# A change to a kernel

A Trainium2 kernel in raw Bass. Each change is traced through the code before it is run; then its result is given, and at the end why.

## The inputs

From the reference program:

~~~python
D_MODEL = 1024
BATCH = 1
SEQ = 256
DEPTH = 2
A_HEADS = 4
A_KEY_DIM = 128
A_VAL_DIM = 128
A_KEY_WIDTH = A_HEADS * A_KEY_DIM
A_WIDTH = A_HEADS * A_VAL_DIM
HGRN_CHUNK = 64
B_WIDTH = D_MODEL - A_WIDTH
B_BLOCKS = 8
B_BLOCK_DIM = B_WIDTH // B_BLOCKS
B_CONV = 4
RG_C = 8.0
C_HEADS = 16
C_HEAD_DIM = D_MODEL // C_HEADS
Q_BLOCK = 128
D_FF = 2816
FFN_CONV = 3
EPS = 1e-6
N_EVEN = (DEPTH + 1) // 2
N_ODD = DEPTH // 2
EVEN_SIZES = (A_KEY_WIDTH, A_KEY_WIDTH, A_WIDTH, A_WIDTH, B_WIDTH, B_WIDTH)
EVEN_IN = sum(EVEN_SIZES)
ODD_SIZES = (D_MODEL, D_MODEL, D_MODEL, C_HEADS)
ODD_IN = sum(ODD_SIZES)
N_MIXERS = 2
N_EVEN_2 = (DEPTH + 1) // 2
N_ODD_2 = DEPTH // 2
MLA_HEADS = 16
QK_NOPE = 64
QK_ROPE = 32
V_DIM = 64
Q_LORA = 384
KV_LORA = 256
MLA_IN = Q_LORA + KV_LORA + QK_ROPE
ROPE_THETA = 10000.0
NEG_INF = -1e30
S5_GROUP = 16
S5_GROUPS = D_MODEL // S5_GROUP
S5_STATE = 64
DT_MIN = 0.001
DT_MAX = 0.1
N_EXPERTS = 8
TOP_K = 2
D_FF_EXPERT = 3584
def setup_inputs(seed=0):
    out = dict(first_inputs(seed))
    for name, value in second_inputs(seed + 1).items():
        if name != "x":
            out[name + "_2"] = value
    return out
def setup_inputs(seed=0):
    import zlib
    import numpy as np
    out = dict(_drawn_inputs(seed))
    spreads = {}
    factors = {'hgrn_lb_logits': 4.924,
     'rg_ba': 8.0,
     'rg_bx': 8.0,
     'ffn_conv_b': 3.364,
     'mix_norm_2': 2.893,
     'mla_q_norm_2': 8.0,
     'mla_kv_norm_2': 5.224,
     's5_lambda_re_2': 64.0,
     's5_lambda_im_2': 26.824,
     's5_log_dt_2': 39.2,
     's5_b_re_2': 59.384,
     's5_b_im_2': 50.248,
     's5_c_re_2': 29.936,
     's5_c_im_2': 51.24,
     'ffn_norm_2': 3.825}
    for name, (base, spread) in spreads.items():
        noise = np.random.default_rng([zlib.crc32(name.encode()), seed]).standard_normal(out[name].shape)
        drawn = base * np.exp(spread * noise) if base else spread * noise
        out[name] = __import__('jax').numpy.asarray(drawn.astype(out[name].dtype))
    for name, factor in factors.items():
        out[name] = (out[name] * factor).astype(out[name].dtype)
    return out
~~~

## The kernel

This version passes the check below. Parts that the changes do not touch are left out, as marked.

~~~python
from contextlib import ExitStack
import numpy as np
import concourse.bass as bass
from concourse import mybir
P = 128
T = 256
D = 1024
KD = D // P
HEADS = 16
HD = D // HEADS
ROPE = 32
EPS = 1e-6
# ... lines 13 to 36 left out
CAP = 88
# ... lines 38 to 44 left out
TURN_B = float(np.float32(np.floor((2 * np.pi - TURN_A) * 2.0**21) / 2.0**21))
TURN_C = float(np.float32(2 * np.pi - TURN_A - TURN_B))
INV_TURN = float(np.float32(1 / (2 * np.pi)))
# ... lines 48 to 130 left out
def build_program(nc, a):
    ctx = ExitStack()
    with ctx:
# ... lines 134 to 156 left out
        tiny = sb("tiny", [P, 24, 8])
        idx = sb("idx", [P, 2, 8], mybir.dt.uint32)
        col = sb("col", [P, 32])
        crowded = sb("crowded", [P, 1], mybir.dt.int32)
        pos_i = sb("pos_i", [1, T], mybir.dt.int32)
        rows_in = nc.dram_tensor("rows_in", (EXPERTS * T, D), F32, kind="Internal").ap()
        rows_out = nc.dram_tensor("rows_out", ((EXPERTS + 2) * CAP, D), F32, kind="Internal").ap()
# ... lines 164 to 168 left out
        before = cst[:, CST["before"]:CST["before"] + P]
# ... lines 170 to 194 left out
        def y_sum(d):
            return ps[:, d // 5, d % 5 * CAP:d % 5 * CAP + CAP]
        def pair(f, k):
            return ps[:, 4 + f % 2 * 2 + k, 0:T]
        def gate_up(f, k):
            return ps[:, 4 + f % 2, k * CAP:(k + 1) * CAP]
# ... lines 201 to 229 left out
        act_own, dve_own = sem("act_own"), sem("dve_own")
# ... lines 231 to 310 left out
        xg = part(12, 3)[:, 0:KD * CAP].rearrange("p (a n) -> p a n", a=KD)
        first_picks = [part(i)[:, 0:2 * CAP].rearrange("p (g n) -> p g n", g=2) for i in (22, 23)]
        ye = part(18, 4)[0:CAP]
        weighted = part(17)[:, 0:2 * CAP].rearrange("p (g n) -> p g n", g=2)
        place = part(23)[0:CAP]
        ysum = part(26, 3)[:, 0:KD * CAP].rearrange("p (a n) -> p a n", a=KD)
# ... lines 317 to 332 left out
        (LMAX, LD0, LD1, LD2, LSUM, LREC, LB, OML, SPA, SPE, SPL, SPM, SP4, SP8, LG0, LG1, MX0, MX1,
         IX0, IX1, CB0, CB1, GA, GB) = range(24)
        scale_of = {"fox": 1.0, "mla": float(np.float32((HD + ROPE) ** -0.5))}
# ... lines 336 to 349 left out
        xl = lead[0][0:CAP, 2 * D:3 * D]
# ... lines 351 to 353 left out
        no_rows = mixT[0:CAP, 0:4].rearrange("p a n -> p (a n)")
# ... lines 355 to 432 left out
        def _(pool):
# ... lines 434 to 438 left out
            for e in range(EXPERTS):
                pool.dma_start(rows_in[e * T:e * T + CAP, :], no_rows).then_inc(mo["scattered"], 16)
            for e in range(EXPERTS - 1, EXPERTS + 2):
                pool.dma_start(rows_out[e * CAP:(e + 1) * CAP, :], no_rows
# ... lines 443 to 451 left out
            def load(e):
                if e > 2:
                    pool.wait_ge(mo["loaded"], 16 * (e - 2))
                pool.dma_start(xl, rows_in[e * T:e * T + CAP, :]).then_inc(mo["loaded"], 16)
# ... lines 456 to 464 left out
            for e in range(EXPERTS - 1):
# ... lines 466 to 469 left out
                pool.dma_start(rows_out[e * CAP:(e + 1) * CAP, :], ye).then_inc(mo["ystored"], 16)
# ... lines 471 to 478 left out
        def _(act):
# ... lines 480 to 709 left out
            def s5_parameters(k):
# ... lines 711 to 718 left out
                act.activation(s5p[:, COS], s5p[:, ABS], ACT.Sin, scale=-1.0,
                               bias=float(np.pi / 2)).then_inc(s5["trig"], 1)
            def mla():
# ... lines 722 to 729 left out
                act.activation(cos, mag_, ACT.Sin, scale=-1.0, bias=float(np.pi / 2)
# ... lines 731 to 746 left out
            def s5_mixer():
# ... lines 748 to 755 left out
                def sincos(q):
# ... lines 757 to 761 left out
                    act.activation(scs[q % 2], scs[q % 2], ACT.Sin, scale=-TWO_PI_SAFE,
                                   bias=float(np.pi / 2)).then_inc(s5["sincos"], 1)
# ... lines 764 to 816 left out
            def experts_gathered():
                with act.Fori(0, EXPERTS * FE_TILES // 4) as i:
                    for j in range(4):
                        n = i * 4 + (FT0["moe"] + j)
                        act.wait_ge(up_ready, 2 * n + 2)
                        act.activation(gbuf[j][:, 0:CAP], gate_up(j, 0), ACT.Silu
                                       ).then_inc(gate_act, 1)
            def experts():
                act.wait_ge(mo["flag"], 1)
                with act.If(act.value_load(crowded[0:1, 0:1], min_val=0, max_val=1) == 1):
# ... lines 827 to 837 left out
                with act.Else():
# ... lines 839 to 841 left out
                    act.activation(ysum[:, 5:8], ps[:, 1, 0:3 * CAP].rearrange("p (a n) -> p a n", a=3),
# ... lines 843 to 845 left out
                    act.activation(ye[:, 512:1024], ps[0:CAP, 3, :], ACT.Copy
# ... lines 847 to 911 left out
        def _(pe):
# ... lines 913 to 946 left out
            def linear(phase, src, ready, first, some=None, ring=WORK, bank0=4):
                tiles, k = LINEAR[phase]
                per = UNIT_TILES if k == KD else tiles
                for i in some or range(tiles):
# ... lines 951 to 962 left out
                    if i % per == per - 1 or i == tiles - 1:
                        pe.wait_ge(tile_ready, n + 1)
                        pe.sem_inc(slot_free, 1)
# ... lines 966 to 976 left out
            def feed_forward(phase):
# ... lines 978 to 1026 left out
                pe.sem_inc(slot_free, 1)
            def dense_seven(phase):
# ... lines 1029 to 1097 left out
                pe.sem_inc(slot_free, 1)
            def hgrn_rglru():
                tiles = LINEAR["even_in"][0]
                def project(i):
# ... lines 1102 to 1115 left out
                    if i % UNIT_TILES == UNIT_TILES - 1 or i == tiles - 1:
                        pe.wait_ge(tile_ready, i + 1)
                        pe.sem_inc(slot_free, 1)
# ... lines 1119 to 1265 left out
            def values(phase, src, k, n0):
                units = len(phase_units(phase))
                for half in range(2):
# ... lines 1269 to 1277 left out
                    if units == 2 or half == 1:
                        pe.wait_ge(at["vtile"], n0 + 2 * half + 2)
                        pe.sem_inc(slot_free, 1)
# ... lines 1281 to 1341 left out
            def s5_mixer():
# ... lines 1343 to 1376 left out
                def glu(i, chunks):
# ... lines 1378 to 1389 left out
                    if chunks[-1] == KD - 1:
                        m.then_inc(tile_ready, 1)
                        if i % UNIT_TILES == UNIT_TILES - 1 or i == 2 * KD - 1:
                            pe.wait_ge(tile_ready, n + 1)
                            pe.sem_inc(slot_free, 1)
# ... lines 1395 to 1486 left out
            def experts_dense():
                pe.sem_inc(mo["gathered"], 2 * EXPERTS)
# ... lines 1489 to 1534 left out
                pe.sem_inc(acc_ready, KD)
# ... lines 1536 to 1541 left out
            def experts_gathered():
                def gather(e):
                    pe.wait_ge(mo["pick"], 2 * e + 2)
                    for b in range(2):
                        for k in range(4):
                            c = 4 * b + k
                            for g in range(2):
                                for s in range(0, P, STRIP):
                                    m = pe.matmul(ps[s:s + STRIP, 2 * e + b, k * CAP:(k + 1) * CAP],
# ... lines 1551 to 1554 left out
                def turn_rows(loads):
                    pe.wait_ge(mo["loaded"], loads)
                    for b in range(2):
                        for k in range(4):
                            for s in range(0, P, STRIP):
                                o = (4 * b + k) * P + s
                                m = pe.matmul(ps[s:s + STRIP, 2 + b, k * CAP:(k + 1) * CAP],
                                              xl[:, o:o + STRIP], ident[0:CAP, 0:CAP],
                                              start=True, stop=True, skip_group_check=True)
                        m.then_inc(mo["gathered"], 1)
                def turn_sums(copies, bank0=6):
                    pe.wait_ge(mo["yetaken"], copies)
                    for d in range(KD):
                        m = pe.transpose(ps[0:CAP, bank0 + d // 4, d % 4 * P:d % 4 * P + P],
# ... lines 1569 to 1571 left out
                def turn_place():
                    pe.wait_ge(mo["weighted"], 2)
                    for g in range(2):
                        m = pe.transpose(ps[0:CAP, 2, g * P:(g + 1) * P], weighted[:, g], ident)
# ... lines 1576 to 1596 left out
                def down(j, loads, hids):
# ... lines 1598 to 1603 left out
                    for d in range(KD):
                        for s in range(0, P, STRIP):
                            o = d * P + s
                            m = pe.matmul(y_sum(d)[s:s + STRIP], w[:, o:o + STRIP],
                                          hid[j][:, 0:CAP], start=False, stop=False,
# ... lines 1609 to 1657 left out
            def experts():
                pe.sem_inc(moe_free, RING)
# ... lines 1660 to 1663 left out
                with pe.If(pe.value_load(crowded[0:1, 0:1], min_val=0, max_val=1) == 0):
# ... lines 1665 to 1667 left out
            pe.sem_inc(slot_free, SLOTS)
# ... lines 1669 to 1704 left out
        def _(dve):
            own = Order(dve, dve_own)
# ... lines 1707 to 2173 left out
                    dve.wait_ge(s5["bu"], q + 1)
                    own.mark(dve.tensor_tensor(E, ur, sin_, ALU.mult))
                    own.mark(dve.tensor_tensor(B, ui, sin_, ALU.mult))
                    dve.wait_ge(s5["sincos"], 2 * q + 2)
                    own.mark(dve.tensor_tensor(C, ui, cos_, ALU.mult))
                    dve.tensor_tensor(A, ur, cos_, ALU.mult).then_inc(s5["rotated"], 1)
                    if q + 1 < KD:
                        if q:
                            dve.wait_ge(s5["state"], q)
                        turns(q + 1)
                    own.wait()
                    if q + 1 < KD:
                        phase(q + 1)
                    own.mark(dve.tensor_tensor(flat(C), flat(C), flat(E), ALU.subtract))
                    dve.wait_ge(s5["rotated"], q + 1)
                    own.mark(dve.tensor_tensor(flat(A), flat(A), flat(B), ALU.add))
                    own.wait()
                    for src, dst in ((A, B), (C, E)):
                        for j in range(4):
                            own.mark(dve.tensor_tensor_scan(
                                dst[:, j],
                                s5p[:, MAG2, 4 * q + j:4 * q + j + 1].to_broadcast([P, PAIRS]),
                                src[:, j], 0.0, ALU.mult, ALU.add))
                    if q:
                        skip(q - 1)
                    own.wait()
                    dve.tensor_tensor(flat(A), flat(B), flat(cos_), ALU.mult)
                    own.mark(dve.scalar_tensor_tensor(out=flat(C), in0=flat(E), scalar=-1.0,
                                                      in1=flat(sin_), op0=ALU.mult, op1=ALU.mult))
                    own.wait()
                    dve.scalar_tensor_tensor(out=flat(B), in0=flat(B), scalar=-1.0,
                                             in1=flat(sin_), op0=ALU.mult, op1=ALU.mult)
                    dve.scalar_tensor_tensor(out=flat(E), in0=flat(E), scalar=-1.0,
                                             in1=flat(cos_), op0=ALU.mult, op1=ALU.mult
                                             ).then_inc(s5["state"], 1)
                skip(KD - 1)
                dve.tensor_tensor(wr[:, :, :], wr[:, :, :], v("ffn_norm", 8, KD).rearrange(
                    "p (c o) -> p c o", o=1).to_broadcast([P, KD, EXPERTS]), ALU.mult
                    ).then_inc(rt["weights"], 1)
                dve.wait_ge(rt["weights"], 1)
                for c in range(KD):
                    dve.wait_ge(tile_taken, TILE0["s5_glu"] + 2 * c + 2)
                    step(dve.tensor_tensor(mixT[:, c], mixT[:, c], sq[:, c], ALU.mult))
                    dve.tensor_tensor(xT[:, c], xT[:, c], mixT[:, c], ALU.add).then_inc(x_ready, 1)
            def skip(q):
                dve.wait_ge(s5["y"], q + 1)
                dve.scalar_tensor_tensor(out=sq[:, q], in0=proj[:, q], scalar=v("s5_d", q),
                                         in1=ps[:, q % 2, 0:T], op0=ALU.mult, op1=ALU.add
                                         ).then_inc(s5["ysum"], 1)
            def router():
                dve.wait_ge(rt["logits"], 1)
                ix = tiny[:, IX0:IX0 + 2, :]
                lg = [col[:, 8 + 8 * g:16 + 8 * g] for g in range(2)]
                dve.tensor_copy(col[:, 8:24], ps[:, 2, 0:16]).then_inc(rt["sums"], 1)
                dve.wait_ge(rt["sums"], 1)
                for g in range(2):
                    own.mark(dve.max(tiny[:, MX0 + g, :], lg[g]))
                own.wait()
                for g in range(2):
                    own.mark(dve.max_index(idx[:, g, :], tiny[:, MX0 + g, :], lg[g]))
                own.wait()
                step(dve.tensor_copy(ix, idx[:, :, :]))
                for g in range(2):
                    own.mark(dve.tensor_scalar(tiny[:, LD0 + g, :], iota8, tiny[:, IX0 + g, 1:2], None,
                                               ALU.is_equal))
                own.wait()
                for g in range(2):
                    dve.scalar_tensor_tensor(out=sel[:, g], in0=iota8, scalar=tiny[:, IX0 + g, 0:1],
                                             in1=tiny[:, LD0 + g, :], op0=ALU.is_equal, op1=ALU.add
                                             ).then_inc(mo["sel"], 1)
                dve.wait_ge(rt["root"], 2)
                step(dve.reciprocal(col[:, 2:4], col[:, 0:2]))
                for g in range(2):
                    dve.tensor_scalar(tiny[:, GA, g:g + 1], tiny[:, MX0 + g, 1:2],
                                      tiny[:, MX0 + g, 0:1], col[:, 2 + g:3 + g], ALU.subtract,
                                      ALU.mult).then_inc(rt["diff"], 1)
                dve.wait_ge(mo["sel"], 2)
                dve.wait_ge(mo["pos"], 1)
                own.mark(dve.tensor_reduce(tiny[:, LMAX, 0:1], ps[:, 3, 16:24], AX.X, ALU.max))
                own.mark(dve.scalar_tensor_tensor(
# ... lines 2254 to 2260 stand in the diff
                picks(0)
                picks(1)
                dve.wait_ge(rt["exp"], 1)
                step(dve.tensor_scalar(tiny[:, GB, 0:2], tiny[:, GA, 0:2], 1.0, None, ALU.add))
                step(dve.reciprocal(tiny[:, GB, 0:2], tiny[:, GB, 0:2]))
                step(dve.tensor_tensor(tiny[:, GA, 0:2], tiny[:, GA, 0:2], tiny[:, GB, 0:2],
                                       ALU.mult))
                for g in range(2):
                    own.mark(dve.tensor_scalar(tiny[:, LG0 + g, :], iota8, tiny[:, IX0 + g, 0:1],
                                               tiny[:, GB, g:g + 1], ALU.is_equal, ALU.mult))
                    own.mark(dve.tensor_scalar(tiny[:, LD0 + g, :], iota8, tiny[:, IX0 + g, 1:2],
                                               tiny[:, GA, g:g + 1], ALU.is_equal, ALU.mult))
                own.wait()
                for g in range(2):
                    dve.tensor_tensor(tiny[:, CB0 + g, :], tiny[:, LG0 + g, :], tiny[:, LD0 + g, :],
                                      ALU.add).then_inc(rt["comb"], 1)
                dve.wait_ge(rt["comb"], 2)
                slot_rows()
            def slot_rows():
                for g in range(2):
                    for k in range(2):
                        own.mark(dve.scalar_tensor_tensor(
                            out=where[:, 2 * g + k, :], in0=iota8, scalar=tiny[:, IX0 + g, k:k + 1],
                            in1=posm[:, g], op0=ALU.is_equal, op1=ALU.mult))
                own.wait()
                step(dve.tensor_reduce(where[:, 4, 0:4], where[:, 0:4, :], AX.X, ALU.add))
                for at_, rows in ((0, T), (4, CAP)):
                    own.mark(dve.scalar_tensor_tensor(
                        out=where[:, 5, at_:at_ + 4].rearrange("p (g k) -> p g k", g=2),
                        in0=tiny[:, IX0:IX0 + 2, 0:2], scalar=float(rows),
                        in1=where[:, 4, 0:4].rearrange("p (g k) -> p g k", g=2),
                        op0=ALU.mult, op1=ALU.add))
                own.wait()
                dve.tensor_copy(idx[:, 0, :], where[:, 5, :]).then_inc(mo["rows"], 1)
            def picks(e):
                count = cst[:, CST["time"] + T // 2:CST["time"] + T // 2 + CAP]
                for g in range(2):
                    dve.tensor_scalar(first_picks[e][:, g], count, posm[:, g, e:e + 1], col[:, 2 + g:3 + g],
                                      ALU.is_equal, ALU.mult).then_inc(mo["pick"], 1)
            def final_norm():
                for g in range(2):
                    dve.wait_ge(fin["root"], g + 1)
                    step(dve.reciprocal(col[:, 6 + g:7 + g], col[:, 4 + g:5 + g]))
                    for half in range(2):
                        dve.scalar_tensor_tensor(
                            out=tokens(2 * g + half), in0=tokens(2 * g + half),
                            scalar=col[:, 6 + g:7 + g], in1=gain_row[:, half * 512:(half + 1) * 512],
                            op0=ALU.mult, op1=ALU.mult).then_inc(out_taken, 1)
            def experts_gathered():
                count = cst[:, CST["time"] + T // 2:CST["time"] + T // 2 + CAP]
                def take_input(e):
                    for b in range(2):
                        dve.wait_ge(mo["gathered"], 2 * e + b + 1)
                        dve.tensor_tensor(
                            xg[:, 4 * b:4 * b + 4],
                            ps[:, (2 if e else 0) + b, 0:4 * CAP].rearrange("p (c n) -> p c n", c=4),
                            v("ffn_norm", 8 + 4 * b, 4).rearrange("p (c o) -> p c o", o=1
                                                                  ).to_broadcast([P, 4, CAP]),
                            ALU.mult).then_inc(mo["xready"], 1)
                def weights(e):
                    for g in range(2):
                        dve.tensor_scalar(weighted[:, g], count, posm[:, g, e:e + 1],
                                          tiny[:, CB0 + g, e:e + 1], ALU.is_equal, ALU.mult
                                          ).then_inc(mo["weighted"], 1)
                def hidden(e, f):
                    n = e * FE_TILES + FT0["moe"] + f
                    dve.wait_ge(gate_act, n + 1)
                    dve.tensor_tensor(hid[f % 4][:, 0:CAP], gbuf[f % 4][:, 0:CAP],
                                      gate_up(f, 1), ALU.mult).then_inc(hid_ready, 1)
                def take_sums(e):
                    dve.wait_ge(moe_free, RING + (e + 1) * FE_TILES)
                    for d, n in ((0, 5), (5, 3))[0:1 if e == EXPERTS - 1 else 2]:
                        dve.tensor_copy(ysum[:, d:d + n], ps[:, d // 5, 0:n * CAP].rearrange(
                            "p (a n) -> p a n", a=n)).then_inc(mo["yetaken"], 1)
                def take_turned(e):
                    if e:
                        dve.wait_ge(mo["ystored"], 16 * e)
                    for b in range(1 if e == EXPERTS - 1 else 2):
                        dve.wait_ge(mo["yturned"], 2 * e + b + 1)
                        dve.tensor_copy(ye[:, b * 512:(b + 1) * 512],
                                        ps[0:CAP, (2 if e == EXPERTS - 1 else 6) + b, :]
                                        ).then_inc(mo["yeready"], 1)
                def add(n, bank):
                    dve.wait_ge(mo["spread"], n + 1)
                    return dve.tensor_tensor(tokens(n), tokens(n), ps[:, bank, :], ALU.add)
                def add_returned(n):
                    g, k = divmod(n, 2)
                    step(dve.scalar_tensor_tensor(
                        out=tok[:, g], in0=returned[:, n], scalar=tiny[:, (GB, GA)[k], g:g + 1],
                        in1=tok[:, g] if k else vtok[:, g], op0=ALU.mult, op1=ALU.add))
                take_input(0)
                dve.wait_ge(mo["htaken"], 4)
                for e in range(EXPERTS):
                    for f in range(FE_TILES):
                        if f % RING == 0 and f < FE_TILES - RING:
                            if f == 0:
                                dve.wait_ge(mo["xready"], 2 * GROUPS * e + 2)
                            dve.sem_inc(mo["xready"], 2)
                        if f == FE_TILES - 1 and e < EXPERTS - 1:
                            dve.wait_ge(up_ready, 2 * (e * FE_TILES + FT0["moe"] + f) + 2)
                            take_input(e + 1)
                        hidden(e, f)
                        if e == 0 and f in (RING, RING + 1):
                            g = f - RING
                            dve.wait_ge(moe_free, RING + RING)
                            dve.tensor_scalar(hrow[:, g], vtok[:, g], col[:, 2 + g:3 + g], None,
                                              ALU.mult).then_inc(mo["rows"], 1)
                        if e and f == 0:
                            take_turned(e - 1)
                        if e == EXPERTS - 2 and f == WEIGHTED_AT:
                            weights(e + 1)
                        if e == EXPERTS - 1 and f == 1:
                            dve.wait_ge(mo["pturned"], 1)
                            dve.tensor_copy(place, ps[0:CAP, 2, 0:T]).then_inc(mo["place"], 1)
                        if e == EXPERTS - 1 and RETURN_AT <= f < RETURN_AT + 4:
                            if f == RETURN_AT:
                                dve.wait_ge(mo["returned"], 16 * 4)
                            add_returned(f - RETURN_AT)
                    take_sums(e)
                take_turned(EXPERTS - 1)
                for n in range(4):
                    add(n, 4 + n).then_inc(fin["tokens"], 1)
            def experts():
                with dve.If(dve.value_load(crowded[0:1, 0:1], min_val=0, max_val=1) == 1):
                    dve.sem_inc(mo["rows"], 2)
                    dve.sem_inc(mo["yeready"], 2 * EXPERTS)
                    for g in range(2):
                        dve.tensor_scalar(mixd[g], ident, col[:, 2 + g:3 + g], None, ALU.mult
                                          ).then_inc(rt["diag"], 1)
                    dve.wait_ge(rt["taken"], 4)
                    feed_forward("moe", False)
                    add_accumulated(3)
                    dve.wait_ge(out_turned, 2)
                    for n in range(4):
                        dve.tensor_copy(tokens(n), ps[:, 2 * (n % 2) + n // 2, :]
                                        ).then_inc(fin["tokens"], 1)
                with dve.Else():
                    experts_gathered()
            for g in range(2):
                dve.wait_ge(lead_act, g + 1)
                step(dve.reciprocal(col[:, 2 + g:3 + g], col[:, g:g + 1]))
                for some in ((slice(0, D),), (slice(0, D // 2), slice(D // 2, D)))[g]:
                    dve.tensor_scalar(vtok[:, g, some], xin[:, g, some], col[:, 2 + g:3 + g], None,
                                      ALU.mult).then_inc(lead_dve, 1)
            dve.wait_ge(small_loaded, 16 * 2)
            for c in range(KD):
                dve.wait_ge(x_turned, c // 2 * 2 + 2)
                dve.tensor_scalar(hT[:, c], acc(c), v("norm_gains", c), None, ALU.mult
                                  ).then_inc(h_ready, 1)
            own.mark(dve.tensor_tensor(tiny[:, LMAX, 0:4], v("lb_logits", 0, 4), v("lb_logits", 4, 4),
                                       ALU.max))
            own.wait()
            step(dve.tensor_tensor(tiny[:, LMAX, 0:4], tiny[:, LMAX, 0:4], v("lb_logits", 8, 4),
                                   ALU.max))
            for r in range(3):
                dve.tensor_tensor(tiny[:, LD0 + r, 0:4], v("lb_logits", 4 * r, 4),
                                  tiny[:, LMAX, 0:4], ALU.subtract).then_inc(lead_dve, 1)
            dve.wait_ge(lead_act, 3)
            step(dve.tensor_tensor(tiny[:, LSUM, 0:4], tiny[:, LD0, 0:4], tiny[:, LD1, 0:4], ALU.add))
            step(dve.tensor_tensor(tiny[:, LSUM, 0:4], tiny[:, LSUM, 0:4], tiny[:, LD2, 0:4],
                                   ALU.add))
            step(dve.reciprocal(tiny[:, LREC, 0:4], tiny[:, LSUM, 0:4]))
            step(dve.tensor_tensor(tiny[:, LB, 0:4], tiny[:, LD0, 0:4], tiny[:, LREC, 0:4], ALU.mult))
            step(dve.tensor_scalar(tiny[:, OML, 0:4], tiny[:, LB, 0:4], -1.0, 1.0, ALU.mult, ALU.add))
            step(dve.tensor_scalar(tiny[:, SPM, 0:4], v("rg_lambda", 0, 4), -1.0, 0.0, ALU.mult,
                                   ALU.max))
            dve.wait_ge(lead_act, 4)
            step(dve.tensor_tensor(tiny[:, SPM, 0:4], tiny[:, SPM, 0:4], tiny[:, SPL, 0:4], ALU.add))
            dve.tensor_scalar(tiny[:, SP4, 0:4], tiny[:, SPM, 0:4], RG_C / 2, None, ALU.mult
                              ).then_inc(rg["rate"], 1)
            dve.tensor_scalar(tiny[:, SP8, 0:4], tiny[:, SPM, 0:4], -RG_C, None, ALU.mult
                              ).then_inc(rg["rate"], 1)
            for c in range(KD):
                dve.wait_ge(x_turned, KD + c // 2 * 2 + 2)
                dve.tensor_copy(xT[:, c], acc(c)).then_inc(x_ready, 1)
            dve.wait_ge(cleared, 2)
            hgrn_rglru()
            dve.wait_ge(mix_ready, mix0["even_out"] + KD)
            weight_sums("ffn0", 0, 0)
            weight_sums("ffn0", 0, 1)
            post_norm("n1", 8)
            input_sums("ffn0")
            dense_seven("ffn0", True)
            post_norm("n3", 24, acc)
            fox()
            dve.wait_ge(mix_ready, mix0["odd_out"] + KD)
            weight_sums("ffn1", 0, 0)
            weight_sums("ffn1", 0, 1)
            post_norm("n5", 40)
            input_sums("ffn1")
            dense_seven("ffn1", True)
            post_norm("n7", 56, acc)
            mla()
            dense_seven("ffn2", False)
            add_accumulated(2)
            s5_mixer()
            router()
            dve.wait_ge(mo["flag"], 1)
            experts()
            final_norm()
def weight_tiles(w):
    k, n = w.shape
    return w.reshape(k // P, P, n // P, P).transpose(1, 2, 0, 3)
def linear_units(w, sizes):
    flat = weight_tiles(w).reshape(P, -1)
    out, at = np.zeros((len(sizes), P, max(sizes)), w.dtype), 0
    for i, n in enumerate(sizes):
        out[i, :, :n] = flat[:, at:at + n]
        at += n
# ... lines 2470 to 2574 left out
~~~

## The check

Each version is built for the chip and then run in the instruction-level simulator with its race detector on. The run must end, and the outputs must be finite and agree with the reference within bounds. A version can fail by a data race, a semaphore race, a deadlock, NaN or inf, wrong values, a read of memory that it has not written, or a refusal by the build. The simulator fills memory that was never written with NaN and refuses most reads of bytes that still belong to an earlier tile.

## Change 1, to the kernel above

~~~diff
--- before.py
+++ after.py
@@ -2254,7 +2254,7 @@
                     out=posm[:].rearrange("p g n -> p (g n)"), in0=ps[:, 3, 0:16], scalar=1.0,
                     in1=sel[:].rearrange("p g n -> p (g n)"), op0=ALU.add, op1=ALU.mult))
                 own.wait()
-                dve.tensor_scalar(crowded[:, :], tiny[:, LMAX, 0:1], float(CAP), None, ALU.is_gt
+                dve.tensor_scalar(crowded[:, :], tiny[:, LMAX, 0:1], 10.0, None, ALU.is_gt
                                   ).then_inc(mo["flag"], 1)
                 dve.tensor_scalar(posm[:], posm[:], -1.0, None, ALU.add).then_inc(mo["posm"], 2)
                 dve.wait_ge(mo["posm"], 2)
~~~

### Trace

1. The diff has one hunk. In `router()`, the VectorE compare that writes `crowded[:, :]` takes `10.0` as its immediate in place of `float(CAP)` = 88.0. Input `tiny[:, LMAX, 0:1]`, output [P, 1] int32, `ALU.is_gt` and `.then_inc(mo["flag"], 1)` stay. No buffer, bank, semaphore or shape moves.

2. Operand legality. The immediate is still an fp32 constant, as 88.0 was, and the Trainium skill states that a VectorE instruction immediate is fp32. The input is fp32 in SBUF and the result is 0 or 1. Nothing new reaches the builder.

3. Producers before the compare. `tensor_reduce(tiny[:, LMAX, 0:1], ps[:, 3, 16:24], AX.X, ALU.max)` is marked, and `own.wait()` stands directly in front of the compare. The compare therefore reads a finished maximum, as before.

4. Value of the flag. `sel` gives each of 256 tokens two experts: `iota8 == IX0` plus the second choice's one-hot. That is 512 choices over 8 experts, so the mean is 64. The maximum count cannot be below 64 if `ps[:, 3, 16:24]` holds the counts, as its use implies; the matmul that fills it is left out. 64 > 10, so `crowded` is 1 on any input. Before, it was 1 only for a count of 89 or more. The runtime effect is that the dense branch is forced.

5. Do all engines agree on the branch? Act has `act.If(... == 1)` with its Else, PE has `pe.If(... == 0)` for its gathered code, and DVE has `dve.If(... == 1)` with `experts_gathered()` under Else. Act's wait is `act.wait_ge(mo["flag"], 1)`, and DVE's is `dve.wait_ge(mo["flag"], 1)` before `experts()`. The PE wait is in left-out lines. All read the same `crowded[0:1, 0:1]`, so with value 1 none is left in the gathered path.

6. Would Pool starve, since its printed loads and stores show no branch? Its code loads `xl`, and it stores `ye` for e = 0..6. Dense supplies substitutes: PE does `pe.sem_inc(mo["gathered"], 2 * EXPERTS)` = 16, the same total as two increments by `turn_rows` or `gather` for each of 8 experts. DVE does `dve.sem_inc(mo["yeready"], 2 * EXPERTS)` = 16, at least the 15 that `take_turned` yields (7 × 2 + 1), and `mo["rows"]` gets 2, as the two `hrow` scalings give. No printed counter is short.

7. Indices. Scatter rows are `e*T + pos`, with pos at most 255, so at most 7 * 256 + 255 = 2047 < 2048. Return rows are `e*CAP + pos`, at most 7 * 88 + 255 = 871 < 880 = (EXPERTS + 2) * CAP. Both stay inside for every count, and the counts themselves are untouched. Is `rows_out` partly unwritten? Pool writes blocks 0 to 6 from `ye` and blocks 7 to 9 from `no_rows`, covering 880 rows.

8. Could Pool's stores of `ye` race in the dense branch, or read unwritten bytes? `ye` is `part(18, 4)[0:CAP]`, an overlay on a shared region. Dense releases Pool, so those reads run beside `feed_forward("moe", False)`. Which parts the dense feed-forward writes lies in left-out lines, so this cannot be settled from the print; no printed dense line on DVE writes `ye`. The stale rows go to `rows_out`, and the only printed consumer, `add_returned`, is in the gathered branch.

9. Dense dataflow on DVE. `mixd[g]` is `ident` scaled by `col[:, 2 + g:3 + g]`, which the router's reciprocal wrote and `step` finished. Then come `rt["taken"]` of 4, `feed_forward`, `add_accumulated(3)` and `out_turned` of 2, followed by four copies into `tokens(n)`, each raising `fin["tokens"]`. The gathered side raises that semaphore four times as well, so the tail sees the same total.

10. Values. The dense branch applies every expert to all tokens; the combine weights `CB0`/`CB1` are zero for unchosen experts and are built before the branch. Capacity is only a condition for the gathered path, so dense remains valid with counts of 11 to 88. The difference should be rounding.

11. Weighing. No ordering, shape or semaphore changes; only the taken branch does. The riskiest access is Pool's early read of `ye` beside the dense branch. The printed substitutes `dve.sem_inc(mo["yeready"], 2 * EXPERTS)` and `pe.sem_inc(mo["gathered"], 2 * EXPERTS)` close starvation, while overlap with hidden dense writes stays unverified. No fault is found in print, so a pass is expected; a race in the fallback is the residual risk.

Verdict before the run: it passes the check (chance of passing: 79 in 100).

### Result

The version deadlocked.

~~~text
DeadlockException: Deadlock detected!
simulate(): machine quiescent with 10 timeline(s) still parked — deadlock:
  Core 0: DVE waits for an instruction of its own.
  The program has branches, so an instruction said to be still to come may never run.
  Core 0: DVE is stuck at I-14358 (TensorScalarPtr, kernel.py:2305): dve_own (Sem136) is 832 and must be >= 836. DVE I-14361 (Reciprocal, kernel.py:2303) would add 1, but comes 2 instructions after this wait, on the same engine.
  Core 0: PL is stuck at I-14379 (EventSemaphore, just after kernel.py:473): barrier_Pool_Activation_PE_DVE_SP_gather (Sem96) is 2 and must be >= 4. SP I-14376 (Drain, just after kernel.py:429) would add 1, but comes 3 instructions after I-360, where SP is stuck; 1 more instruction would add to it.
  Core 0: ACT is stuck at I-14371 (EventSemaphore, just after kernel.py:871): barrier_Pool_Activation_PE_DVE_SP_release (Sem97) is 0 and must be >= 1. PL I-14380 (EventSemaphore) would add 4, but comes 1 instruction after I-14379, where PL is stuck.
  Core 0: PE is stuck at I-14373 (EventSemaphore, just after kernel.py:1539): ba
~~~

## Trying a fix

DVE is stuck in `final_norm()`: `dve_own` is 832 and must be >= 836. The first reciprocal is already done; the `Reciprocal` named as still to come is the second group's. Both branches are built, so `own` counts the marks of both, but only one runs. Under `dve.Else()`, `add_returned` is called for four values of `f`, and each call's `step` marks once: 4, exactly the shortfall. With `10.0` the flag is 1, the dense branch runs and those four never come. The dense branch's hidden helpers likely mark nothing, since the passing gathered run needed no substitute. The message is cut, but PL, ACT and PE show barrier waits. The repair must supply the four in the dense branch, beside its other substitutes; no other printed DVE counter is short.

~~~diff
--- before.py
+++ after.py
@@ -2385,4 +2385,5 @@
                     dve.sem_inc(mo["rows"], 2)
                     dve.sem_inc(mo["yeready"], 2 * EXPERTS)
+                    dve.sem_inc(dve_own, 4)
                     for g in range(2):
                         dve.tensor_scalar(mixd[g], ident, col[:, 2 + g:3 + g], None, ALU.mult
~~~

The first wait in `final_norm()` then finds 836, the second 837. The increment follows the `own.wait()` in `slot_rows()`, after which no marked instruction is outstanding, so it cannot stand in for unfinished work. The gathered branch is untouched. What remains is what the deadlock may have hidden: what stands behind the stuck wait, or wrong dense values. The other engines having reached the barrier favours a pass. Chance of passing: 71 in 100.

The patched version passed the check.

The run confirms that the four missing increments were the whole fault under this check; the patched version was not run on a chip. The patch cures the fault: the forced dense branch stays, no overlap is given up, and the end of that branch would also serve. The forecast's "other engines having reached the barrier" is false: the message has SP stuck at I-360, before its `Drain`. That the hidden helpers mark nothing was a guess, which the pass of the kernel before the change supports; the patched run does not decide it, since the dense branch lacks the four gathered marks whatever its helpers mark.

## Why change 1 failed

`own = Order(dve, dve_own)` evidently fixes its wait targets while the program is emitted, so marks in either runtime branch raise them, and each branch must supply the total of the marks in both. `Order` and `step` are defined in left-out lines; the rule is inferred from the printed code, the message and the passing run. A chip would hang too: the four increments stand in the branch not taken, and the one still to come stands behind that wait on VectorE's own in-order queue. `float(CAP)` was protected only because its test inputs avoided the dense branch.

The trace in hindsight. Step 6 ended "No printed counter is short". It recounted the cross-engine semaphores `gathered`, `yeready` and `rows`, and no step counted `dve_own`, the semaphore by which VectorE waits on itself; steps 3 and 9 used its waits only as ordering. Step 9 compared only `fin["tokens"]` and concluded "the tail sees the same total", which holds for that semaphore but says nothing of `dve_own`. Step 11's "No ordering, shape or semaphore changes" overlooked that changing the branch taken changes which increments run, and its "No fault is found in print" rested on the missing count. Its "close starvation" holds for Pool, which the message has at a barrier, but not for VectorE.

The substitutes that step 6 quoted were the hint, as they balance other counters by hand and none names `dve_own`.

Step 4's bound of 64 and step 6's totals 16, 15 and 2 recount correctly. Step 8's possible `ye` race was left open; the patched version keeps that code and passed with the race detector on.

To carry over. When a change alters which runtime branch is taken, total every semaphore increment in each branch, including an engine's own ordering counter whose targets are fixed at emission, and compare each total with every wait that counts it, after the branches join and on other engines.
